# Two-layer mixer network with attention, delta rule, recurrence and product-key experts

A Trainium2 kernel in Tile, and a series of changes to it. Each change is traced through the code, then its result is given.

For each of two layers, `run` normalises the residual with `hmod`, runs `mixer` (attention, delta-rule and recurrent branches), joins the branches in `merge`, and then routes the tokens from `T0` on to experts in `peer`. Most projections split fp32 operands into a high and a low `F32R` part and sum three TensorE products in one PSUM tile; ScalarE and VectorE move results to SBUF, and branch outputs, gates and early expert activations pass through DRAM tiles. The PSUM tags `mm`, `acc`, `px` and `pg` have two one-bank slots each, which fills all eight banks. `ada` computes the modulation columns in `self.mods` from `self.mb`, in pieces: the first sixteen before layer 0's mixer, the others inside `merge`. The scheduler derives semaphores from each tile's reads and writes, and a slot or a closed pool's bytes are passed on only after the last access to the tile that held them.

## The inputs

The reference program's inputs, by name, type and shape:

~~~text
x: float32 [1, 256, 1024]
c: float32 [1, 1024]
ctx: float32 [1, 256, 1024]
c_ctx: float32 [1024]
w_ada: float32 [2, 1024, 6144]
b_ada: float32 [2, 6144]
norm1_g: float32 [2, 1024]
norm2_g: float32 [2, 1024]
w_in: float32 [2, 1024, 12320]
attn_qn_g: float32 [2, 64]
attn_kn_g: float32 [2, 64]
lam_q1: float32 [2, 64]
lam_k1: float32 [2, 64]
lam_q2: float32 [2, 64]
lam_k2: float32 [2, 64]
attn_sub_g: float32 [2, 128]
gdn_conv_w: float32 [2, 5, 3072]
gdn_a_log: float32 [2, 2, 8]
gdn_dt_bias: float32 [2, 2, 8]
gdn_norm_g: float32 [2, 128]
lru_conv_w: float32 [2, 5, 1024]
lru_conv_b: float32 [2, 1024]
lru_w_r: float32 [2, 2, 16, 64, 64]
lru_b_r: float32 [2, 2, 1024]
lru_w_i: float32 [2, 2, 16, 64, 64]
lru_b_i: float32 [2, 2, 1024]
lru_lambda: float32 [2, 2, 1024]
w_branch: float32 [2, 3, 1024, 1024]
w_out: float32 [2, 1024, 1024]
peer_wq: float32 [2, 1024, 2048]
peer_subkeys: float32 [2, 8, 2, 128, 128]
peer_u: float32 [2, 16384, 1024]
peer_v: float32 [2, 16384, 1024]
~~~

## The kernel

This version passes the check below. Parts that the changes do not touch are left out, as marked.

~~~python
import math
from contextlib import ExitStack
import numpy as np
import concourse.bass as bass
from concourse import mybir
F32 = mybir.dt.float32
F32R = mybir.dt.float32r
BF16 = mybir.dt.bfloat16
I32 = mybir.dt.int32
U32 = mybir.dt.uint32
AF = mybir.ActivationFunctionType
ALU = mybir.AluOpType
AX = mybir.AxisListType
PSUM = bass.MemoryType.PSUM
P = 128
NTOK = 512
NC = 256
DEPTH = 2
EPS = 1e-6
CST = {}
_o = 0
for _n, _w in (("ident", 128), ("inclT0", 128), ("inclT1", 128), ("off64", 128), ("prot", 128), ("sel1", 16),
# ... lines 23 to 25 left out
CSTW = _o
B_AQ, B_AK, B_AV, B_BQ, B_BK, B_BV, B_Z, B_CX, B_CG, B_MG = 0, 8, 16, 24, 32, 40, 48, 56, 64, 72
class Net:
    def __init__(self, tc, ctx, I, out, dbg=None, stop=None):
# ... lines 30 to 35 left out
        pool = lambda name, **kw: ctx.enter_context(tc.tile_pool(name=name, **kw))
# ... lines 37 to 42 left out
    def nm(self, s):
        self.uid += 1
        return f"{s}_{self.uid}"
    def t(self, pool, shape, dt=F32, tag=None, bufs=1):
        return pool.tile(shape, dt, name=self.nm(tag), tag=tag, bufs=bufs)
    def mm(self):
        return self.t(self.pp, [P, 512], F32, "mm", 2)
    def acc(self):
        return self.t(self.pp, [P, 512], F32, "acc", 2)
    def px(self):
        return self.t(self.pp, [P, 512], F32, "px", 2)
    def pg(self):
        return self.t(self.pp, [P, 512], F32, "pg", 2)
    def dbgout(self, name, ap):
        if name in self.dbg:
            self.nc.sync.dma_start(self.dbg[name], ap)
    def split(self, h, l, src, pool=False):
        self.S.copy(h, src)
        if pool:
            self.nc.gpsimd.tensor_tensor(l, src, h.bitcast(F32), ALU.subtract)
        else:
            self.V.tensor_tensor(l, src, h.bitcast(F32), ALU.subtract)
    def mm3(self, out, lh, ll, rh, rl, first, last):
        mm = self.T.matmul
        mm(out, lh, rh, start=first, stop=False)
        mm(out, lh, rl, start=False, stop=False)
        mm(out, ll, rh, start=False, stop=last)
    def rsqrt(self, pool, x, tag, n=3):
        V = self.V
        shp = list(x.shape)
        y = self.t(pool, shp, F32, tag + "y", 2)
        s = self.t(pool, shp, F32, tag + "s", 2)
        V.tensor_scalar(y.bitcast(I32), x.bitcast(I32), 1, None, ALU.arith_shift_right)
        V.tensor_scalar(y.bitcast(I32), y.bitcast(I32), -1.0, float(0x5F3759DF), ALU.mult, ALU.add)
        for _ in range(n):
            V.tensor_tensor(s, y, y, ALU.mult)
            V.scalar_tensor_tensor(s, s, -0.5, x, ALU.mult, ALU.mult)
            V.scalar_tensor_tensor(y, s, 1.5, y, ALU.add, ALU.mult)
        return y
    def wblock(self, dram):
        raw = self.t(self.wp, [P, 1024], F32, "wraw", 4)
        self.nc.sync.dma_start(raw, dram)
        wh = self.t(self.wp, [P, 1024], F32R, "wh", 2)
        wl = self.t(self.wp, [P, 1024], F32R, "wl", 2)
        self.wsum += self.wshare
        onp = self.wsum >= 1.0
        self.wsum -= 1.0 if onp else 0.0
        self.split(wh, wl, raw, onp)
        return wh, wl
    def tblock(self, ps, dram, t0, hl=None):
        hh, hlo = hl or (self.hh, self.hl)
        wh, wl = self.wblock(dram)
        for k in range(8):
            s = slice(k * P, (k + 1) * P)
            self.mm3(ps, wh[:, s], wl[:, s], hh[:, k, t0:], hlo[:, k, t0:], k == 0, k == 7)
    def consts(self):
        nc, V, cp = self.nc, self.V, self.cp
        c = cp.tile([P, CSTW], F32, name="cst")
        nc.sync.dma_start(c, self.I["cst"])
        self.C = {k: c[:, a:b] for k, (a, b) in CST.items()}
        self.identR = cp.tile([P, P], F32R, name="identR")
        V.tensor_copy(self.identR, self.C["ident"])
        self.selR = cp.tile([P, 32], F32R, name="selR")
        V.tensor_copy(self.selR, c[:, CST["sel1"][0]:CST["selh"][1]])
        self.onesR = cp.tile([P, P], F32R, name="onesR")
        ones = cp.tile([P, P], F32, name="ones")
# ... lines 109 to 111 left out
        self.sel8 = cp.tile([8, 512], F32R, name="sel8R")
        with self.tc.tile_pool(name="s8p", bufs=1) as p:
            s8 = p.tile([8, 512], F32, name="s8")
            nc.sync.dma_start(s8, self.I["sel8"])
            V.tensor_copy(self.sel8, s8)
        self.mods = cp.tile([P, 2, 48, 2], F32, name="mods")
        self.q8 = cp.tile([P, 8], F32, name="q8")
        nc.sync.dma_start(self.q8, self.I["q8"])
    def ada_setup(self, pool):
        nc, V, S = self.nc, self.V, self.S
        self.mb = self.t(pool, [P, 2, 1024], F32, "mb")
        nc.sync.dma_start(self.mb, self.I["cond"].partition_broadcast(P))
        for c in range(2):
            th = self.t(pool, [P, 1024], F32, "adaj")
            S.activation(th, self.mb[:, c], AF.Tanh, scale=0.5)
            V.scalar_tensor_tensor(self.mb[:, c], th, 1.0, self.mb[:, c], ALU.add, ALU.mult)
        self.bada = self.t(pool, [P, 2, 48], F32, "bada")
        nc.sync.dma_start(self.bada, self.I["bada"].rearrange("l p m -> p l m"))
    def ada(self, pool, l, m0, m1, share):
        V, S = self.V, self.S
        for m in range(m0, m1):
            w = self.t(pool, [P, 1024], F32, "adaw", 2)
            self.nc.sync.dma_start(w, self.I["wada"][l, m])
            for cnd in range(2):
                if l == 1 and cnd == 0 and m >= 16:
                    continue
                o = self.mods[:, l, m, cnd:cnd + 1]
                self.asum += share
                if self.asum >= 1.0:
                    self.asum -= 1.0
                    pr = self.t(pool, [P, 1024], F32, "adaj", 1)
                    self.nc.gpsimd.tensor_tensor(pr, w, self.mb[:, cnd], ALU.mult)
                    S.activation(pr, pr, AF.Copy, scale=0.5, accum_out=o)
                    V.tensor_tensor(o, o, self.bada[:, l, m:m + 1], ALU.add)
                else:
                    junk = self.t(pool, [P, 1024], F32, "adaj", 1)
                    V.tensor_tensor_reduce(junk, w, self.mb[:, cnd], 0.5, self.bada[:, l, m:m + 1], ALU.mult, ALU.add, o)
    asum = 0.0
    def hmod(self, pool, x, gname, l, mshift, mscale, t0):
        V, S = self.V, self.S
        g = self.t(pool, [P, 8], F32, "hg")
        self.nc.sync.dma_start(g, self.I[gname][l])
        A = self.t(pool, [P, 8, 2], F32, "hA")
# ... lines 155 to 173 left out
    def mixer(self, l, need):
# ... lines 175 to 178 left out
        with ExitStack() as es:
            pool = lambda name: es.enter_context(self.tc.tile_pool(name=self.nm(name), bufs=1))
# ... lines 181 to 193 left out
    def mix_params(self, mp, l):
# ... lines 195 to 209 left out
        lam4 = mp.tile([P, 4, 64], F32, name=self.nm("lam4"), tag="lam4")
        nc.sync.dma_start(lam4, I["lam4"][l].partition_broadcast(P))
        e = mp.tile([P, 2], F32, name=self.nm("lame"), tag="lame")
        jk = mp.tile([P, 64], F32, name=self.nm("lamj"), tag="lamj")
# ... lines 214 to 216 left out
        self.nlam = mp.tile([P, 1], F32, name=self.nm("nlam"), tag="nlam")
        V.tensor_tensor(self.nlam, e[:, 1:2], e[:, 0:1], ALU.subtract)
        V.tensor_scalar(self.nlam, self.nlam, -lam_init, None, ALU.add)
        x = mp.tile([P, 8, 2], F32, name=self.nm("spx"), tag="spx")
        V.tensor_scalar(x, self.llam, -1.0, None, ALU.mult)
        sp = self.softplus(mp, x, "lsp")
        self.ch = mp.tile([P, 8, 2], F32, name=self.nm("ch"), tag="ch")
        V.tensor_scalar(self.ch, sp, -4.0, None, ALU.mult)
        self.nch = mp.tile([P, 8, 2], F32, name=self.nm("nch"), tag="nch")
        V.tensor_scalar(self.nch, sp, 4.0, None, ALU.mult)
    def _ld(self, mp, name, shape, l):
        t = mp.tile(shape, F32, name=self.nm(name), tag=name)
        self.nc.sync.dma_start(t, self.I[name][l])
        return t
    def softplus(self, pool, x, tag):
        V, S = self.V, self.S
# ... lines 233 to 248 left out
    def gdn_gates(self, mp, l):
# ... lines 250 to 258 left out
        with self.tc.tile_pool(name=self.nm("gg"), bufs=1) as gp:
# ... lines 260 to 269 left out
            G = self.t(gp, [96, 4, P], F32, "gG")
            D = self.t(gp, [96, 4, P], F32, "gD")
# ... lines 272 to 304 left out
    def conv(self, ps, w, n, seg0, out, bias=None):
        V, S = self.V, self.S
# ... lines 307 to 318 left out
    def ssq(self, x, ps, sel, first, last):
        n = x.shape[-1]
        sq, qh, ql = self.r([P, n]), self.r([P, n], F32R), self.r([P, n], F32R)
        self.S.activation(sq, x, AF.Square)
        self.split(qh, ql, sq)
        self.T.matmul(ps, sel, qh, start=first, stop=False)
        self.T.matmul(ps, sel, ql, start=False, stop=last)
    def rows_rsqrt(self, ps, n, scale, eps, post=None):
        V, S, T = self.V, self.S, self.T
# ... lines 328 to 345 left out
    def rowb(self, row, hl, lo, hi):
        b = self.px()
        h, lw = hl
        n = h.shape[0]
        lhs = self.identR[:n, row:row + 1].to_broadcast([n, P])
        self.T.matmul(b[:, :hi - lo], lhs, h[:, lo:hi], start=True, stop=False)
        self.T.matmul(b[:, :hi - lo], lhs, lw[:, lo:hi], start=False, stop=True)
        return b[:, :hi - lo]
    def gdn_group(self, mp, gp, l, g):
# ... lines 355 to 359 left out
        N = NTOK - T0
# ... lines 361 to 395 left out
        W, X = mk([P, 16, P], "W"), mk([P, 16, P], "X")
# ... lines 397 to 399 left out
        for hh in range(2):
# ... lines 401 to 407 left out
            for d in range(2):
# ... lines 409 to 411 left out
                E, EG = self.rg(), self.rg()
# ... lines 413 to 434 left out
        for hh in range(2):
            h = 2 * g + hh
            for d in range(2):
                hd = 2 * hh + d
                St = None
                for si, c in enumerate((0, 1, 2, 3) if d == 0 else (1, 0, 3, 2)):
# ... lines 441 to 443 left out
                    R = vN[:, hh, c]
                    if d == 0:
                        R = mk([P, P], "R0", F32, 1)
                        V.tensor_scalar(R, vN[:, hh, c], bc, None, ALU.mult)
                    if St is not None:
# ... lines 449 to 451 left out
                        R = R2
# ... lines 453 to 468 left out
                    if si < 3:
# ... lines 470 to 477 left out
                        St = S2
        return qT
    def gdn_finish(self, l, g, qT):
        nc, V, S, I = self.nc, self.V, self.S, self.I
        T0, N = self.T0, NTOK - self.T0
        so = self.acc()
        for hh in range(2):
            self.ssq(qT[:, hh, T0:], so[:8, :N], self.selR[:, 7 - hh:15 - hh], hh == 0, hh == 1)
        rs = self.rows_rsqrt(so[:8, :N], N, 1.0 / P, EPS)
        for hh in range(2):
# ... lines 488 to 494 left out
            V.tensor_tensor(y, y, th, ALU.mult)
            nc.sync.dma_start(self.ysd[1][:, h, T0:], y)
    def unit_inverse(self, gp, W, X):
        nc, V = self.nc, self.V
        d1 = self.tc.dram_tile([4, 16, 32, 32], F32, name=self.nm("dblk"))
        d2 = self.tc.dram_tile([4, 16, 32, 32], F32, name=self.nm("dinv"))
        for b in range(4):
            s = slice(32 * b, 32 * b + 32)
            nc.sync.dma_start(d1[b].rearrange("u i j -> i u j"), W[s, :, s])
        A = self.t(gp, [64, 32, 32], F32, "inv")
        tm = self.t(gp, [64, 272], F32, "invt", 1)
        nc.sync.dma_start(A, d1.rearrange("b u i j -> (b u) i j"))
        nc.gpsimd.affine_select(A, A, [[1, 32], [-1, 32]], ALU.is_gt, 0.0, base=0, channel_multiplier=0)
        nc.gpsimd.memset(A.rearrange("p i j -> p (i j)")[:, ::33], 1.0)
        nc.gpsimd.memset(X, 0.0)
        for j in range(1, 31):
            m = 31 - j
            t = tm[:, :m * j].rearrange("p (a b) -> p a b", b=j)
            V.tensor_tensor(t, A[:, j + 1:, j:j + 1].to_broadcast([64, m, j]), A[:, j:j + 1, :j].to_broadcast([64, m, j]),
                                    ALU.mult)
            V.tensor_tensor(A[:, j + 1:, :j], A[:, j + 1:, :j], t, ALU.add)
        nc.sync.dma_start(d2.rearrange("b u i j -> (b u) i j"), A)
        for b in range(4):
            s = slice(32 * b, 32 * b + 32)
            nc.sync.dma_start(X[s, :, s], d2[b].rearrange("u i j -> i u j"))
    def gdn_levels(self, gp, W, X):
        V, S, T = self.V, self.S, self.T
        mk = lambda shape, tag, bufs=1: self.t(gp, shape, F32, tag, bufs)
        idt = self.C["ident"]
        v4 = lambda ap: ap.rearrange("p (a b) -> p a b", a=4)
        H = 64
        lo, up = slice(0, H), slice(H, P)
        for hd in range(4):
            d = hd % 2
            us = slice(4 * hd, 4 * hd + 4)
            Wu, Xu = W[:, us], X[:, us]
            pt = v4(self.pg())
            for c in range(4):
                T.transpose(pt[:, c], Xu[:, c], idt)
            xt = self.rg()
            S.copy(xt, pt)
            B = self.rg()
            V.tensor_tensor(B, Wu, self.C["off64"][:, None, :].to_broadcast([P, 4, P]), ALU.mult)
            pp = v4(self.pg())
            for c in range(4):
                T.matmul(pp[:, c], B[:, c], xt[:, c], start=True, stop=True)
            p = self.rg()
            S.copy(p, pp)
            pf, pq = v4(self.pg()), v4(self.pg())
            xs = mk([P, 4, H], "xs", 2)
            p2 = mk([H, 4, H], "p2", 2)
            for c in range(4):
                if d == 0:
                    T.matmul(pf[:, c], Xu[:, c], p[:, c], start=True, stop=True)
                    T.matmul(pq[lo, c, lo], p[lo, c, lo], Xu[lo, c, lo], start=True, stop=True)
                else:
                    T.matmul(pf[:, c], p[:, c], Xu[:, c], start=True, stop=True)
                    T.matmul(pq[up, c, lo], Xu[up, c, up], p[up, c, up], start=True, stop=True)
            if d == 0:
                V.tensor_tensor(xs[lo], Xu[lo, :, lo], pq[lo, :, lo], ALU.add)
                V.tensor_tensor(Xu, xt, pf, ALU.add)
                r22 = lambda c: Xu[up, c, up]
            else:
                V.tensor_tensor(xs[up], xt[up, :, up], pq[up, :, lo], ALU.add)
                V.tensor_tensor(Xu, Xu, pf, ALU.add)
                r22 = lambda c: xs[up, c]
            pr = v4(self.pg())
            for c in range(4):
                T.matmul(pr[lo, c, lo], Wu[up, c, lo], r22(c), start=True, stop=True)
            S.copy(p2, pr[lo, :, lo])
            for c in range(4):
                if d == 0:
                    T.matmul(pr[lo, c, up], xs[lo, c], p2[:, c], start=True, stop=True)
                else:
                    T.matmul(pr[up, c, lo], p2[:, c], Xu[lo, c, lo], start=True, stop=True)
            if d == 0:
                S.copy(Xu[lo, :, up], pr[lo, :, up])
            else:
                S.copy(Xu[up, :, lo], pr[up, :, lo])
    def lru_chunk(self, l, m):
        nc, V, S, T, I = self.nc, self.V, self.S, self.T, self.I
# ... lines 576 to 579 left out
        self.conv(ps, self.lcw[:, m], NTOK, 0, xc, self.lcb[:, m:m + 1])
        self.split(xh, xl, xc)
        raw = self.t(self.wp, [P, 4, P], F32, "wraw", 4)
        nc.sync.dma_start(raw, I["lw"][l, m])
        wh, wl = self.t(self.wp, [P, 4, P], F32R, "wh", 2), self.t(self.wp, [P, 4, P], F32R, "wl", 2)
        self.split(wh, wl, raw)
        hs = []
        for d in range(2):
            th = []
            for i in range(2):
                pg = self.px()
                j = 2 * d + i
                self.mm3(pg, wh[:, j], wl[:, j], xh, xl, True, True)
                t = self.r()
                S.activation(t, pg, AF.Tanh, scale=0.5, bias=self.lb[:, m, j:j + 1])
                th.append(t)
            ch, nch = self.ch[:, m, d:d + 1], self.nch[:, m, d:d + 1]
            a, ta = self.r(), self.r()
            S.activation(a, th[0], AF.Exp, scale=ch, bias=ch)
            S.activation(ta, th[0], AF.Tanh, scale=nch, bias=nch)
            q = th[0]
            S.activation(q, a, AF.Square)
            V.scalar_tensor_tensor(q, q, 1.0, ta, ALU.add, ALU.mult)
            S.activation(q, q, AF.Sqrt, scale=0.25)
            b = th[1]
            V.scalar_tensor_tensor(b, b, 1.0, xc, ALU.add, ALU.mult)
            V.tensor_tensor(b, b, q, ALU.mult)
            h = self.r()
            if d == 0:
                V.tensor_tensor_scan(h, a, b, 0.0, ALU.mult, ALU.add)
            else:
                rv = lambda t, s: t[:, s * NC:(s + 1) * NC][:, ::-1]
                V.tensor_tensor_scan(rv(h, 0), rv(a, 0), rv(b, 0), 0.0, ALU.mult, ALU.add)
                V.tensor_tensor_scan(rv(h, 1), rv(a, 1), rv(b, 1), h[:, 0:1], ALU.mult, ALU.add)
            hs.append(h)
        pg = self.mm()
        self.tblock(pg[:, :N], I["win"][l, B_CG + m], T0)
        x = pg[:, :N]
        g, y = self.r([P, N]), self.r([P, N])
        S.activation(g, x, AF.Square)
        V.tensor_scalar(g, g, 0.044715, 1.0, ALU.mult, ALU.add)
        V.tensor_tensor(g, g, x, ALU.mult)
        S.activation(g, g, AF.Tanh, scale=math.sqrt(2 / math.pi))
        V.scalar_tensor_tensor(g, g, 1.0, x, ALU.add, ALU.mult)
        nc.gpsimd.tensor_tensor(y, hs[0][:, T0:], hs[1][:, T0:], ALU.add)
        V.scalar_tensor_tensor(y, y, 0.5, g, ALU.mult, ALU.mult)
        nc.sync.dma_start(self.ysd[2][:, m, T0:], y)
    def att_pair(self, ap, l, g):
        nc, V, S, T, I = self.nc, self.V, self.S, self.T, self.I
        mk = lambda shape, tag, dt=F32, bufs=1: self.t(ap, shape, dt, tag, bufs)
        idt = self.C["ident"]
        T0, N = self.T0, NTOK - self.T0
        raw = mk([P, 4, NTOK], "araw")
        ss = self.acc()
        for hh in range(2):
            for w in (1, 0):
# ... lines 636 to 638 left out
                b = 2 * hh + w
                S.copy(raw[:, b, t0:], ps[:, :NTOK - t0])
                self.ssq(raw[:, b, t0:], ss[:8, t0:], self.selR[:, 22 - 2 * b:30 - 2 * b], hh == 0 and w == 1, hh == 1 and w == 0)
        rs = self.rows_rsqrt(ss[:8], NTOK, 1.0 / 64, EPS)
        oA = mk([P, 2, NTOK], "oA")
        for hh in range(2):
            for w in range(2):
                t0 = T0 if w == 0 else 0
                b = 2 * hh + w
                pb = self.px()
                sl = self.sel8[:, b * P:(b + 1) * P]
                T.matmul(pb[:, t0:], sl, rs[0][:, t0:], start=True, stop=False)
                T.matmul(pb[:, t0:], sl, rs[1][:, t0:], start=False, stop=True)
                x = raw[:, b]
                V.scalar_tensor_tensor(x[:, t0:], x[:, t0:], self.qkg[:, w:w + 1], pb[:, t0:], ALU.mult, ALU.mult)
        for hh in range(2):
            h = 2 * g + hh
            hl = []
            for w in range(2):
                t0 = T0 if w == 0 else 0
                x = raw[:, 2 * hh + w]
                pr = self.px()
                xl = x[:, NC:]
                T.matmul(pr[:, :NC], self.C["prot"], xl, start=True, stop=True)
                u = self.r([P, NC])
# ... lines 664 to 679 left out
            for sg in range(T0 // NC, 2):
# ... lines 681 to 683 left out
                for qi in range(2):
                    q0 = sg * NC + qi * P
                    sm = mk([P, 8], "asm", F32, 3)
                    pe = []
                    for c in range(2):
                        rows = slice(64 * c, 64 * c + 64)
                        sc = self.px()[:, :nk]
                        self.mm3(sc, qh[rows, q0:q0 + P], ql[rows, q0:q0 + P], kh[rows, :nk], kl[rows, :nk], True, True)
                        V.tensor_reduce(sm[:, c:c + 1], sc, AX.X, ALU.max)
                        V.tensor_scalar(sm[:, 2 + c:3 + c], sm[:, c:c + 1], -0.125, None, ALU.mult)
                        e = self.r([P, nk])
                        S.activation(e, sc, AF.Exp, scale=0.125, bias=sm[:, 2 + c:3 + c], accum_out=sm[:, 4 + c:5 + c])
                        pe.append(e)
                    V.reciprocal(sm[:, 6:8], sm[:, 4:6])
                    V.tensor_scalar(sm[:, 7:8], sm[:, 7:8], self.nlam, None, ALU.mult)
                    V.tensor_scalar(pe[0], pe[0], sm[:, 6:7], None, ALU.mult)
                    V.scalar_tensor_tensor(pe[0], pe[1], sm[:, 7:8], pe[0], ALU.mult, ALU.add)
                    pt = self.px().rearrange("p (a b) -> p a b", a=4)
                    for c in range(kc):
                        T.transpose(pt[:, c], pe[0][:, c * P:(c + 1) * P], idt)
                    qs = slice(qi * P, (qi + 1) * P)
                    self.split(ah[:, :kc, qs], al[:, :kc, qs], pt[:, :kc])
                po = self.px()[:, :NC]
                for c in range(kc):
                    cs = slice(c * P, (c + 1) * P)
                    self.mm3(po, vh[:, cs], vl[:, cs], ah[:, c], al[:, c], c == 0, c == kc - 1)
                S.copy(oA[:, hh, sg * NC:(sg + 1) * NC], po)
        so = self.acc()
        for hh in range(2):
            self.ssq(oA[:, hh, T0:], so[:8, :N], self.selR[:, 7 - hh:15 - hh], hh == 0, hh == 1)
        rs = self.rows_rsqrt(so[:8, :N], N, 1.0 / P, EPS)
        for hh in range(2):
            y = self.r([P, N])
            V.scalar_tensor_tensor(y, oA[:, hh, T0:], self.subg, self.rowb(hh, rs, 0, N), ALU.mult, ALU.mult)
            nc.sync.dma_start(self.ysd[0][:, 2 * g + hh, T0:], y)
    def merge(self, l, x):
        nc, V, S, I = self.nc, self.V, self.S, self.I
        T0, N = self.T0, NTOK - self.T0
        with self.tc.tile_pool(name=self.nm("mg"), bufs=1) as p:
            mk = lambda shape, tag, dt=F32, bufs=1: self.t(p, shape, dt, tag, bufs)
            self.ada_setup(p)
            ya = mk([P, 8, N], "ya")
            pair = lambda: (mk([P, 8, N], "yh", F32R, 2), mk([P, 8, N], "yl", F32R, 2))
            for k in (2, 1, 0):
                yh, yl = pair()
                for c in range(8):
                    raw = mk([P, N], "yraw", F32, 3)
                    nc.sync.dma_start(raw, self.ysd[k][:, c, T0:])
                    self.split(yh[:, c], yl[:, c], raw)
                for d in range(8):
                    pg, pb = self.mm(), self.acc()
                    self.tblock(pg[:, :N], I["win"][l, B_MG + 8 * k + d], T0)
                    th = mk([P, N], "mth", F32, 2)
                    S.activation(th, pg[:, :N], AF.Tanh, scale=0.5)
                    self.tblock(pb[:, :N], I["wbr"][l, k, d], 0, (yh, yl))
                    if k == 2:
                        V.scalar_tensor_tensor(ya[:, d], th, 1.0, pb[:, :N], ALU.add, ALU.mult)
                    else:
                        V.scalar_tensor_tensor(th, th, 1.0, pb[:, :N], ALU.add, ALU.mult)
                        V.tensor_tensor(ya[:, d], ya[:, d], th, ALU.add)
                self.ada(p, l, 16 + 8 * (2 - k), 24 + 8 * (2 - k), 0.75)
                if k == 0:
                    self.ada(p, l, 40, 48, 0.75)
                    if l + 1 < DEPTH:
                        self.ada(p, l + 1, 0, 16, 0.75)
            yh, yl = pair()
            for c in range(8):
                self.split(yh[:, c], yl[:, c], ya[:, c])
            gt = mk([P, 8, 2], "mgt")
            V.tensor_scalar(gt[:, :, T0 // NC:], self.mods[:, l, 16:24, T0 // NC:], 0.5, None, ALU.mult)
            for d in range(8):
                ps = self.mm()
                self.tblock(ps[:, :N], I["wout"][l, d], 0, (yh, yl))
                self.residual(ps[:, :N], x[:, d], gt[:, d], T0)
    def residual(self, src, x, gate, T0):
        for sg in range(T0 // NC, 2):
            a, b = sg * NC, (sg + 1) * NC
            self.V.scalar_tensor_tensor(x[:, a:b], src[:, a - T0:b - T0], gate[:, sg:sg + 1], x[:, a:b], ALU.mult, ALU.add)
    def peer(self, l, T0, xd):
        nc, V, S, T, I = self.nc, self.V, self.S, self.T, self.I
        N = NTOK - T0
        NG = N // P
        gd = self.tc.dram_tile([P, P, N], F32, name=self.nm("gate"))
        hd = self.tc.dram_tile([self.REARLY, P, N], F32, name=self.nm("early"))
        with self.tc.tile_pool(name=self.nm("gel"), bufs=1) as gl:
            with self.tc.tile_pool(name=self.nm("rt"), bufs=1) as rp:
                self.route(rp, l, T0, NG, gd, gl, hd)
            with self.tc.tile_pool(name=self.nm("pv"), bufs=1) as vp:
                self.experts(vp, gl, l, T0, N, gd, hd, xd)
    REARLY = 64
    def expert_h(self, gl, l, j, T0, N):
        ps = self.mm()[:, :N]
        self.tblock(ps, self.I["u"][l, j], T0)
        e = self.t(gl, [P, N], F32, "ge", 5)
        self.S.activation(e, ps, AF.Gelu_apprx_tanh)
        return e
    def route(self, rp, l, T0, NG, gd, gl, hd):
        nc, V, S, T, I = self.nc, self.V, self.S, self.T, self.I
        mk = lambda shape, tag, dt=F32, bufs=1: self.t(rp, shape, dt, tag, bufs)
        idt = self.C["ident"]
        N = NG * P
        self.r = lambda shape=None, dt=F32: self.t(rp, shape or [P, N], dt, "rr", 4)
        sk = mk([P, 16, P], "sk")
        nc.sync.dma_start(sk, I["sk"][l])
        sraw = mk([P, NG, 16, P], "sraw")
        ss = self.acc()
        for hc in range(16):
            ps = self.mm()[:, :N]
# ... lines 792 to 794 left out
            for half in range(2):
                row = hc - 8 * half
                if 0 <= row < 8:
                    if row == 0 and half == 1:
                        ssl = ss
                        ss = self.acc()
                    self.ssq(q, ss[:8, :N], self.selR[:, 7 - row:15 - row], row == 0, row == 7)
            pt = self.px().rearrange("p (a b) -> p a b", a=4)
            for g in range(NG):
                T.matmul(pt[:, g], q[:, g * P:(g + 1) * P], sk[:, hc], start=True, stop=True)
            S.copy(sraw[:, :, hc], pt[:, :NG])
        rsN = mk([P, NG, 16], "rsN")
        for half, a in enumerate((ssl, ss)):
            x = self.r([8, N])
            V.tensor_scalar(x, a[:8, :N], 1.0 / P, EPS, ALU.mult, ALU.add)
            pt = self.px().rearrange("p (a b) -> p a b", a=4)
            for g in range(NG):
                T.transpose(pt[:, g, :8], x[:, g * P:(g + 1) * P], idt[:8, :8])
            S.copy(rsN[:, :, 8 * half:8 * half + 8], pt[:, :NG, :8])
        rsN = self.rsqrt(rp, rsN, "rn")
        iT = mk([P, 3, N], "iT")
        it16 = self.C["iota16"]
        for g in range(NG):
            s = mk([P, 16, P], "s", F32, 1)
            V.tensor_tensor(s, sraw[:, g], rsN[:, g].unsqueeze(2).to_broadcast([P, 16, P]), ALU.mult)
            tv, ti = mk([P, 16, 16], "tv"), mk([P, 16, 16], "ti", U32)
            bv, bi = mk([P, 8, 16], "bv"), mk([P, 8, 16], "bi", U32)
            def top16(vals, idx, src, work):
                V.max(vals[:, 0:8], src)
                V.max_index(idx[:, 0:8], vals[:, 0:8], src)
                V.match_replace(work, vals[:, 0:8], src, -3.0e38)
                V.max(vals[:, 8:16], work)
                V.max_index(idx[:, 8:16], vals[:, 8:16], work)
            for h in range(8):
                for hc in (2 * h, 2 * h + 1):
                    top16(tv[:, hc], ti[:, hc], s[:, hc], mk([P, P], "tw", F32, 2))
                cand, cw = mk([P, 16, 16], "cand", F32, 2), mk([P, 256], "cw", F32, 2)
                V.tensor_tensor(cand, tv[:, 2 * h].unsqueeze(2).to_broadcast([P, 16, 16]),
                                tv[:, 2 * h + 1:2 * h + 2].to_broadcast([P, 16, 16]), ALU.add)
                top16(bv[:, h], bi[:, h], cand.rearrange("p a b -> p (a b)"), cw)
            gt, gs = mk([P, 8, 16], "gt"), mk([P, 8], "gs")
            V.tensor_tensor(gt, bv, bv[:, :, 0:1].to_broadcast([P, 8, 16]), ALU.subtract)
            S.activation(gt, gt, AF.Exp)
            V.tensor_reduce(gs, gt, AX.X, ALU.add)
            V.reciprocal(gs, gs)
            V.tensor_tensor(gt, gt, gs.unsqueeze(2).to_broadcast([P, 8, 16]), ALU.mult)
            tf = mk([P, 16, 16], "tf")
            V.tensor_copy(tf, ti)
            sel = [gt]
            for w in range(2):
                pi, pf = mk([P, 8, 16], "pi", U32), mk([P, 8, 16], "pf")
                if w == 0:
                    V.tensor_scalar(pi, bi, 4, None, ALU.logical_shift_right)
                else:
                    V.tensor_scalar(pi, bi, 15, None, ALU.bitwise_and)
                V.tensor_copy(pf, pi)
                oh = mk([P, P, 16], "oh")
                V.tensor_tensor(oh, pf.rearrange("p a b -> p (a b)").unsqueeze(2).to_broadcast([P, P, 16]),
                                it16[:, None, :].to_broadcast([P, P, 16]), ALU.is_equal)
                for h in range(8):
                    oo = oh[:, 16 * h:16 * h + 16]
                    V.tensor_tensor(oo, oo, tf[:, 2 * h + w:2 * h + w + 1].to_broadcast([P, 16, 16]), ALU.mult)
                ix = mk([P, P], "ix", F32, 2)
                V.tensor_reduce(ix, oh, AX.X, ALU.add)
                sel.append(ix)
            pt = self.px().rearrange("p (a b) -> p a b", a=4)
            for k, src in enumerate((sel[1], sel[2], gt.rearrange("p a b -> p (a b)"))):
                T.transpose(pt[:, k], src, idt)
            S.copy(iT[:, :, g * P:(g + 1) * P], pt[:, :3])
            for n0 in range(g * P, (g + 1) * P, 64):
                st = mk([P, P, 64], "st")
                for n in range(n0, n0 + 64, 4):
                    pg = (self.px, self.pg)[n // 4 % 2]().rearrange("p (a b) -> p a b", a=4)
                    for k in range(4):
                        a, b = mk([P, P], "oa", F32, 4), mk([P, P], "ob", F32, 4)
                        V.tensor_scalar(a, self.C["iota"], iT[:, 0, n + k:n + k + 1], None, ALU.is_equal)
                        V.tensor_scalar(b, self.C["iota"], iT[:, 1, n + k:n + k + 1], iT[:, 2, n + k:n + k + 1],
                                        ALU.is_equal, ALU.mult)
                        T.matmul(pg[:, k], a, b, start=True, stop=True)
                    S.copy(st[:, :, n - n0:n - n0 + 4].rearrange("p j n -> p n j"), pg)
                nc.scalar.dma_start(gd[:, :, n0:n0 + 64].rearrange("j i n -> i j n"), st)
        for j in range(self.REARLY):
            e = self.expert_h(gl, l, j, T0, N)
            nc.gpsimd.dma_start(hd[j], e)
    def experts(self, vp, gl, l, T0, N, gd, hd, xd):
        nc, V, S, T, I = self.nc, self.V, self.S, self.T, self.I
        mk = lambda shape, tag, dt=F32, bufs=1: self.t(vp, shape, dt, tag, bufs)
        GB = 4
        acc = mk([P, 8, N], "pacc")
        for jg in range(0, P, GB):
            hs, vs = [], []
            for j in range(jg, jg + GB):
                if j < self.REARLY:
                    e = self.t(gl, [P, N], F32, "ge", 5)
                    nc.sync.dma_start(e, hd[j])
                else:
                    e = self.expert_h(gl, l, j, T0, N)
                gt = mk([P, N], "pg", F32, 4)
                nc.sync.dma_start(gt, gd[j])
                V.tensor_tensor(e, e, gt, ALU.mult)
                ah, al = mk([P, N], "pah", F32R, 2 * GB), mk([P, N], "pal", F32R, 2 * GB)
                self.split(ah, al, e)
                raw = mk([P, 1024], "vraw", F32, 3)
                nc.sync.dma_start(raw, I["v"][l, j])
                vh, vl = mk([P, 1024], "vh", F32R, GB + 2), mk([P, 1024], "vl", F32R, GB + 2)
                self.split(vh, vl, raw)
                hs.append((ah, al))
                vs.append((vh, vl))
            for d in range(8):
                ps = self.acc()[:, :N]
                ds = slice(d * P, (d + 1) * P)
                for b in range(GB):
                    self.mm3(ps, vs[b][0][:, ds], vs[b][1][:, ds], hs[b][0], hs[b][1], b == 0, b == GB - 1)
                if jg == 0:
                    V.tensor_copy(acc[:, d], ps)
                else:
                    V.tensor_tensor(acc[:, d], acc[:, d], ps, ALU.add)
        for d in range(8):
            x = mk([P, NTOK], "px", F32, 2)
            nc.sync.dma_start(x[:, T0:], xd[:, d, T0:])
            self.residual(acc[:, d], x, self.mods[:, l, 40 + d], T0)
            if l == DEPTH - 1:
                nc.gpsimd.dma_start(self.out[:, d], x[:, T0:])
            else:
                nc.gpsimd.dma_start(xd[:, d, T0:], x[:, T0:])
    def run(self):
        nc = self.nc
        xd = self.tc.dram_tile([P, 8, NTOK], F32, name="xres")
        stop = self.stop
        for l in range(DEPTH):
            need = l < DEPTH - 1
            T0 = 0 if need else NC
            with self.tc.tile_pool(name=self.nm("nrm1"), bufs=1) as p:
                x = self.t(p, [P, 8, NTOK], F32, "x")
                nc.sync.dma_start(x, self.I["xT"] if l == 0 else xd)
                if l == 0:
                    self.ada_setup(p)
                    self.ada(p, l, 0, 16, 0.3)
                self.hmod(p, x, "n1g", l, 0, 1, 0)
            if l == 0:
                nc.gpsimd.dma_start(xd, self.I["xT"])
            self.wshare = 0.0
            self.mixer(l, need)
            self.wshare = 0.0
            for k in range(3):
                self.dbgout(f"ys{l}{k}", self.ysd[k])
            if stop == f"mix{l}":
                return
            with self.tc.tile_pool(name=self.nm("nrm2"), bufs=1) as p:
                x = self.t(p, [P, 8, NTOK], F32, "x")
                nc.sync.dma_start(x, xd)
                self.merge(l, x)
                self.dbgout(f"xm{l}", x)
                nc.gpsimd.dma_start(xd, x)
                with self.tc.tile_pool(name=self.nm("nrm3"), bufs=1) as p3:
                    self.hmod(p3, x, "n2g", l, 3, 4, T0)
# ... lines 951 to 954 left out
def build(tc, I, out, dbg=None, stop=None):
    with ExitStack() as ctx:
        net = Net(tc, ctx, I, out, dbg, stop)
        net.run()
def prepare(i):
    f = lambda a: np.ascontiguousarray(a)
    L, D = DEPTH, 1024
    A = {}
    kc = lambda w: w.reshape(8, P, w.shape[1] // P, P).transpose(2, 1, 0, 3).reshape(w.shape[1] // P, P, 8 * P)
    col = lambda v, n: v.reshape(L, n, P).transpose(0, 2, 1)
    X = np.concatenate([i["ctx"][0], i["x"][0]], 0)
# ... lines 966 to 979 left out
    A["qkg"] = np.stack([np.tile(i["attn_qn_g"], (1, 2)), np.tile(i["attn_kn_g"], (1, 2))], 2)
# ... lines 981 to 1033 left out
    put("cos", np.tile(np.cos(a64), (2, 1)))
    put("sin", np.tile(np.sin(a64), (2, 1)))
# ... lines 1036 to 1045 left out
def kernel(**inputs):
# ... lines 1047 to 1051 left out
    aps = {k: nc.dram_tensor(f"in_{k}", a.shape, mybir.dt.from_np(a.dtype), kind="ExternalInput").ap() for k, a in arrays.items()}
    out = nc.dram_tensor("out_0", (P, 8, NC), F32, kind="ExternalOutput").ap()
# ... lines 1054 to 1059 left out
~~~

## The check

Each version is built for the chip and then run in the instruction-level simulator with its race detector on. The run must end, and the outputs must be finite and agree with the reference within bounds. A version can fail by a data race (a PSUM bank conflict among them), a semaphore race, a deadlock, NaN or inf, wrong values, a read of memory that it has not written, or a refusal by the build. The simulator fills memory that was never written with NaN and refuses most reads of bytes that still belong to an earlier tile. Tile gives a tile its slot at its first write; tiles of one tag take their slots in the order in which the code first writes them, while other ready work may be reordered; a deadlock over slots is found when the kernel is built.

## Change 1, to the kernel above

~~~diff
--- before.py
+++ after.py
@@ -715,13 +715,12 @@
         for hh in range(2):
             y = self.r([P, N])
             V.scalar_tensor_tensor(y, oA[:, hh, T0:], self.subg, self.rowb(hh, rs, 0, N), ALU.mult, ALU.mult)
-            nc.sync.dma_start(self.ysd[0][:, 2 * g + hh, T0:], y)
+            nc.gpsimd.dma_start(self.ysd[0][:, 2 * g + hh, T0:], y)
     def merge(self, l, x):
         nc, V, S, I = self.nc, self.V, self.S, self.I
         T0, N = self.T0, NTOK - self.T0
         with self.tc.tile_pool(name=self.nm("mg"), bufs=1) as p:
             mk = lambda shape, tag, dt=F32, bufs=1: self.t(p, shape, dt, tag, bufs)
-            self.ada_setup(p)
             ya = mk([P, 8, N], "ya")
             pair = lambda: (mk([P, 8, N], "yh", F32R, 2), mk([P, 8, N], "yl", F32R, 2))
             for k in (2, 1, 0):
@@ -741,11 +740,6 @@
                     else:
                         V.scalar_tensor_tensor(th, th, 1.0, pb[:, :N], ALU.add, ALU.mult)
                         V.tensor_tensor(ya[:, d], ya[:, d], th, ALU.add)
-                self.ada(p, l, 16 + 8 * (2 - k), 24 + 8 * (2 - k), 0.75)
-                if k == 0:
-                    self.ada(p, l, 40, 48, 0.75)
-                    if l + 1 < DEPTH:
-                        self.ada(p, l + 1, 0, 16, 0.75)
             yh, yl = pair()
             for c in range(8):
                 self.split(yh[:, c], yl[:, c], ya[:, c])
@@ -811,7 +805,7 @@
             for g in range(NG):
                 T.transpose(pt[:, g, :8], x[:, g * P:(g + 1) * P], idt[:8, :8])
             S.copy(rsN[:, :, 8 * half:8 * half + 8], pt[:, :NG, :8])
-        rsN = self.rsqrt(rp, rsN, "rn")
+        rsN = self.rsqrt(rp, rsN, "rq")
         iT = mk([P, 3, N], "iT")
         it16 = self.C["iota16"]
         for g in range(NG):
~~~

The change issues the attention output store from the gpsimd queue, removes `ada_setup` and all `ada` calls from `merge`, and gives `route`'s `rsqrt` the tag prefix `rq`. Two things are to be checked: whether every column of `self.mods` read by `merge`, `hmod` and `experts` is still written beforehand, and whether the tags `rqy` and `rqs` clash with no other tile in `rp`.

`consts` makes `self.mods = cp.tile([P, 2, 48, 2], F32, name="mods")`, and its columns are filled in `ada` through `o = self.mods[:, l, m, cnd:cnd + 1]`. The one call left is `self.ada(p, l, 0, 16, 0.3)` in `run`, under `if l == 0:`. It writes columns 0 to 15 of layer 0 for both conditions, the two chunks of eight that the first `hmod` call names with 0 and 1.

Layer 0's `merge` then executes `V.tensor_scalar(gt[:, :, T0 // NC:], self.mods[:, l, 16:24, T0 // NC:], 0.5, None, ALU.mult)`. Columns 16 to 23 belonged to the deleted call at `k == 2`, since 16 + 8 * 0 = 16. No instruction fills them now, so VectorE reads memory that was never written. This read comes before the second `hmod`, before `experts` with columns 40 to 47, and before all of layer 1, whose 48 columns are also unfilled.

In `rsqrt` the tags are `tag + "y"` and `tag + "s"`, giving `rqy` and `rqs`. The printed tags of `rp`, such as `rr`, `rsN` and `s`, differ from both, so this place holds.

Verdict: it reads memory that it has not written, or goes out of bounds.

Result: the version read memory that it had not written, or went out of bounds.

~~~text
RuntimeError: Attempt to read data for sbuf tensor mods_88 (id: 13) accessed memory that's uninitialized
~~~

## Change 2, to the kernel above

~~~diff
--- before.py
+++ after.py
@@ -558,7 +558,7 @@
                 V.tensor_tensor(xs[up], xt[up, :, up], pq[up, :, lo], ALU.add)
                 V.tensor_tensor(Xu, Xu, pf, ALU.add)
                 r22 = lambda c: xs[up, c]
-            pr = v4(self.pg())
+            pr = v4(self.px())
             for c in range(4):
                 T.matmul(pr[lo, c, lo], Wu[up, c, lo], r22(c), start=True, stop=True)
             S.copy(p2, pr[lo, :, lo])
@@ -598,7 +598,7 @@
             S.activation(a, th[0], AF.Exp, scale=ch, bias=ch)
             S.activation(ta, th[0], AF.Tanh, scale=nch, bias=nch)
             q = th[0]
-            S.activation(q, a, AF.Square)
+            V.tensor_tensor(q, a, a, ALU.mult)
             V.scalar_tensor_tensor(q, q, 1.0, ta, ALU.add, ALU.mult)
             S.activation(q, q, AF.Sqrt, scale=0.25)
             b = th[1]
@@ -621,9 +621,9 @@
         V.tensor_tensor(g, g, x, ALU.mult)
         S.activation(g, g, AF.Tanh, scale=math.sqrt(2 / math.pi))
         V.scalar_tensor_tensor(g, g, 1.0, x, ALU.add, ALU.mult)
-        nc.gpsimd.tensor_tensor(y, hs[0][:, T0:], hs[1][:, T0:], ALU.add)
+        V.tensor_tensor(y, hs[0][:, T0:], hs[1][:, T0:], ALU.add)
         V.scalar_tensor_tensor(y, y, 0.5, g, ALU.mult, ALU.mult)
-        nc.sync.dma_start(self.ysd[2][:, m, T0:], y)
+        nc.gpsimd.dma_start(self.ysd[2][:, m, T0:], y)
     def att_pair(self, ap, l, g):
         nc, V, S, T, I = self.nc, self.V, self.S, self.T, self.I
         mk = lambda shape, tag, dt=F32, bufs=1: self.t(ap, shape, dt, tag, bufs)
@@ -715,13 +715,12 @@
         for hh in range(2):
             y = self.r([P, N])
             V.scalar_tensor_tensor(y, oA[:, hh, T0:], self.subg, self.rowb(hh, rs, 0, N), ALU.mult, ALU.mult)
-            nc.sync.dma_start(self.ysd[0][:, 2 * g + hh, T0:], y)
+            nc.gpsimd.dma_start(self.ysd[0][:, 2 * g + hh, T0:], y)
     def merge(self, l, x):
         nc, V, S, I = self.nc, self.V, self.S, self.I
         T0, N = self.T0, NTOK - self.T0
         with self.tc.tile_pool(name=self.nm("mg"), bufs=1) as p:
             mk = lambda shape, tag, dt=F32, bufs=1: self.t(p, shape, dt, tag, bufs)
-            self.ada_setup(p)
             ya = mk([P, 8, N], "ya")
             pair = lambda: (mk([P, 8, N], "yh", F32R, 2), mk([P, 8, N], "yl", F32R, 2))
             for k in (2, 1, 0):
~~~

The change takes `pr` in `gdn_levels` from `px`, moves two `lru_chunk` operations to VectorE and two output stores to the gpsimd queue, and drops `ada_setup` from `merge`. Two things are to be checked: whether `pr` can obtain a `px` slot while `pf` and `pq` are in use, and whether `self.mb` and `self.bada` still name live tiles when `merge` calls `ada`.

In `gdn_levels`, `pt`, `pp`, `pf` and `pq` are `pg` tiles, and `pr` is now the only `px` tile. `px` has two slots of its own, and `pr` ends at the copy into `Xu`. `pf` and `pq` can fill both `pg` slots without holding `pr` back.

`ada_setup` assigns `self.mb`, and its remaining call is in `run`, in pool `nrm1`, whose `with` ends before `self.mixer(l, need)`. `merge` still calls `ada`, which reads `self.mb[:, cnd]`. A tile's release waits for all its readers, so the 8 KiB per partition of `mb` stay taken while the mixer's pools open on the bytes of `nrm1`.

A mixer tile on those bytes waits for the release of `mb`. The release waits for the multiply in `merge`. That multiply's `w` lies in `mg`, which opens on bytes the mixer's pools give up when they end, and the mixer cannot end. Behind it, two `mm` tiles wait to be copied out, a third finds no slot, later `tblock` calls keep both `wh` slots, and the four `wraw` slots fill, so `nc.sync.dma_start(raw, I["lw"][l, m])` waits too.

Verdict: it deadlocks.

Result: the version deadlocked.

~~~text
DeadlockException: Deadlock detected!
Tile mm_169_624 (needed by I-631, InstMatmult from kernel.py::67) is waiting for a slot of tag 'mm' of pool 'ps' (bufs=2); all of that tag's slots are held by mm_129_451, mm_159_572.
Tile wh_190_730 (needed by I-732, InstTensorCopy from kernel.py::60) is waiting for a slot of tag 'wh' of pool 'wts' (bufs=2); all of that tag's slots are held by wh_171_627, wh_181_679.
Tile wraw_382_1561 (needed by I-1562, InstDMACopy from kernel.py::583) is waiting for a slot of tag 'wraw' of pool 'wts' (bufs=4); all of that tag's slots are held by wraw_189_728, wraw_199_780, wraw_209_832, wraw_375_1517.
If the tiles on a line above must be live at the same time, raise bufs= for their tag or give some of them another tag.
  line 1053, in kernel: with tile.TileContext(nc) as tc:
~~~

## Change 3, to the kernel above

~~~diff
--- before.py
+++ after.py
@@ -876,43 +876,59 @@
         for j in range(self.REARLY):
             e = self.expert_h(gl, l, j, T0, N)
             nc.gpsimd.dma_start(hd[j], e)
+    def expert_terms(self, vp, gl, l, j, T0, N, gd, hd, nb):
+        nc, I = self.nc, self.I
+        mk = lambda shape, tag, dt=F32, bufs=1: self.t(vp, shape, dt, tag, bufs)
+        if j < self.REARLY:
+            e = self.t(gl, [P, N], F32, "ge", 5)
+            nc.sync.dma_start(e, hd[j])
+        else:
+            e = self.expert_h(gl, l, j, T0, N)
+        gt = mk([P, N], "pgt", F32, 4)
+        nc.sync.dma_start(gt, gd[j])
+        self.V.tensor_tensor(e, e, gt, ALU.mult)
+        ah, al = mk([P, N], "pah", F32R, nb + 3), mk([P, N], "pal", F32R, nb + 3)
+        self.split(ah, al, e)
+        raw = mk([P, 1024], "vraw", F32, 3)
+        nc.sync.dma_start(raw, I["v"][l, j])
+        vh, vl = mk([P, 1024], "vh", F32R, nb + 2), mk([P, 1024], "vl", F32R, nb + 2)
+        self.split(vh, vl, raw)
+        return vh, vl, ah, al
     def experts(self, vp, gl, l, T0, N, gd, hd, xd):
-        nc, V, S, T, I = self.nc, self.V, self.S, self.T, self.I
+        nc, V, T = self.nc, self.V, self.T
         mk = lambda shape, tag, dt=F32, bufs=1: self.t(vp, shape, dt, tag, bufs)
-        GB = 4
-        acc = mk([P, 8, N], "pacc")
-        for jg in range(0, P, GB):
-            hs, vs = [], []
-            for j in range(jg, jg + GB):
-                if j < self.REARLY:
-                    e = self.t(gl, [P, N], F32, "ge", 5)
-                    nc.sync.dma_start(e, hd[j])
-                else:
-                    e = self.expert_h(gl, l, j, T0, N)
-                gt = mk([P, N], "pg", F32, 4)
-                nc.sync.dma_start(gt, gd[j])
-                V.tensor_tensor(e, e, gt, ALU.mult)
-                ah, al = mk([P, N], "pah", F32R, 2 * GB), mk([P, N], "pal", F32R, 2 * GB)
-                self.split(ah, al, e)
-                raw = mk([P, 1024], "vraw", F32, 3)
-                nc.sync.dma_start(raw, I["v"][l, j])
-                vh, vl = mk([P, 1024], "vh", F32R, GB + 2), mk([P, 1024], "vl", F32R, GB + 2)
-                self.split(vh, vl, raw)
-                hs.append((ah, al))
-                vs.append((vh, vl))
-            for d in range(8):
-                ps = self.acc()[:, :N]
-                ds = slice(d * P, (d + 1) * P)
-                for b in range(GB):
-                    self.mm3(ps, vs[b][0][:, ds], vs[b][1][:, ds], hs[b][0], hs[b][1], b == 0, b == GB - 1)
-                if jg == 0:
-                    V.tensor_copy(acc[:, d], ps)
-                else:
-                    V.tensor_tensor(acc[:, d], acc[:, d], ps, ALU.add)
+        D = [slice(d * P, (d + 1) * P) for d in range(8)]
+        if N == NC:
+            banks = [self.acc(), self.acc(), self.px(), self.px()]
+            z = mk([P, P], "zero", F32R)
+            V.tensor_scalar(z, self.identR.bitcast(F32), 0.0, None, ALU.mult)
+            for b in banks:
+                T.matmul(b, z[:8], self.sel8, start=True, stop=False)
+            for j in range(P):
+                vh, vl, ah, al = self.expert_terms(vp, gl, l, j, T0, N, gd, hd, 2)
+                for d in range(8):
+                    ps = banks[d // 2][:, d % 2 * NC:d % 2 * NC + NC]
+                    for i, (v, a) in enumerate(((vh, ah), (vh, al), (vl, ah))):
+                        T.matmul(ps, v[:, D[d]], a, start=False, stop=j == P - 1 and d % 2 == 1 and i == 2)
+            out = [banks[d // 2][:, d % 2 * NC:d % 2 * NC + NC] for d in range(8)]
+        else:
+            GB = 4
+            acc = mk([P, 8, N], "pacc")
+            for jg in range(0, P, GB):
+                ts = [self.expert_terms(vp, gl, l, j, T0, N, gd, hd, GB) for j in range(jg, jg + GB)]
+                for d in range(8):
+                    ps = self.acc()[:, :N]
+                    for b, (vh, vl, ah, al) in enumerate(ts):
+                        self.mm3(ps, vh[:, D[d]], vl[:, D[d]], ah, al, b == 0, b == GB - 1)
+                    if jg == 0:
+                        V.tensor_copy(acc[:, d], ps)
+                    else:
+                        V.tensor_tensor(acc[:, d], acc[:, d], ps, ALU.add)
+            out = [acc[:, d] for d in range(8)]
         for d in range(8):
-            x = mk([P, NTOK], "px", F32, 2)
+            x = mk([P, NTOK], "xr", F32, 2)
             nc.sync.dma_start(x[:, T0:], xd[:, d, T0:])
-            self.residual(acc[:, d], x, self.mods[:, l, 40 + d], T0)
+            self.residual(out[d], x, self.mods[:, l, 40 + d], T0)
             if l == DEPTH - 1:
                 nc.gpsimd.dma_start(self.out[:, d], x[:, T0:])
             else:
~~~

The change factors the expert loads into `expert_terms` and, when `N == NC`, accumulates all experts in four PSUM tiles opened by a zero matmul. Two things are to be checked: whether that matmul leaves both column halves of each bank at zero and ready to accumulate, and whether nothing else needs an `acc` or `px` slot until `residual` has read `banks`.

`z` is `self.identR` times 0.0, and `sel8` is an `[8, 512]` tile that `consts` copies from loaded data. `T.matmul(b, z[:8], self.sel8, start=True, stop=False)` contracts over 8 partitions and writes 128 by 512 fp32 zeros, one full 2 KiB bank. The Trainium skill, on its page "PSUM — Partial Sum Buffer", states that such a first matmul clears the written-bits of the bank and sets those of its output columns. All 512 columns thus hold 0 with the bit set. The 128 * 3 products of each `d` use `start=False`, so both 256-column halves accumulate and neither clears its neighbour.

`acc` and `px` have two slots each, and `banks` takes all four. Inside the `j` loop `expert_h` uses `self.mm()`, while `split` and `wblock` use SBUF tiles. The `acc` and `px` tiles of `route` have their last reads in `route`, so their slots pass on to `banks`. `residual` allocates nothing and has one PSUM tensor input, `src`.

With `N` at 512 the other branch keeps four experts live, against 7 `pah` and 6 `vh` slots.

Verdict: it passes the check.

Result: the version passed the check.
